# A change to a kernel

A Trainium2 kernel in Tile for eight cores. Each change is traced through the code before it is run; then its result is given, and at the end why.

## The inputs

From the reference program:

~~~python
D_MODEL = 2048
BATCH = 1
SEQ = 512
DEPTH = 1
MEM_LEN = 256
HEAD_DIM = 128
N_CONV_GROUPS = 4
CONV_W = N_CONV_GROUPS * HEAD_DIM
CONV_K = 31
N_FOX_HEADS = 8
FOX_W = N_FOX_HEADS * HEAD_DIM
N_MEM_HEADS = 4
MEM_W = N_MEM_HEADS * HEAD_DIM
MIX_W = CONV_W + FOX_W + MEM_W
Q_BLOCK = 128
EPS = 1e-6
FORGET_BIAS_INIT = 2.0
SPLITS = (
    CONV_W,
    2 * CONV_W,
    3 * CONV_W,
    3 * CONV_W + FOX_W,
    3 * CONV_W + 2 * FOX_W,
    3 * CONV_W + 3 * FOX_W,
    3 * CONV_W + 3 * FOX_W + N_FOX_HEADS,
    3 * CONV_W + 4 * FOX_W + N_FOX_HEADS,
    3 * CONV_W + 4 * FOX_W + N_FOX_HEADS + MEM_W,
)
D_IN = 3 * CONV_W + 4 * FOX_W + N_FOX_HEADS + 2 * MEM_W
kernel_name = "hybrid_conformer_fox_memory_layer"
_drawn_inputs = setup_float32
def setup_float32(seed: int = 0) -> dict:
    key = jax.random.key(0)
    ks = jax.random.split(key, 16)
    n = jax.random.normal
    f32 = jnp.float32
    return {
        "x": n(ks[0], (BATCH, SEQ, D_MODEL), f32),
        "mem": n(ks[1], (BATCH, MEM_LEN, D_MODEL), f32),
        "norm_g": 1.0 + 0.05 * n(ks[2], (DEPTH, D_MODEL), f32),
        "mem_norm_g": 1.0 + 0.05 * n(ks[3], (DEPTH, D_MODEL), f32),
        "w_in": n(ks[4], (DEPTH, D_MODEL, D_IN), f32) * D_MODEL ** -0.5,
        "b_f": FORGET_BIAS_INIT + 0.1 * n(ks[5], (DEPTH, N_FOX_HEADS), f32),
        "conv_w": n(ks[6], (DEPTH, CONV_K, CONV_W), f32) * CONV_K ** -0.5,
        "conv_b": 0.02 * n(ks[7], (DEPTH, CONV_W), f32),
        "conv_ln_g": 1.0 + 0.05 * n(ks[8], (DEPTH, CONV_W), f32),
        "conv_ln_b": 0.02 * n(ks[9], (DEPTH, CONV_W), f32),
        "w_conv_pw": n(ks[10], (DEPTH, CONV_W, CONV_W), f32) * CONV_W ** -0.5,
        "w_mem_kv": n(ks[11], (DEPTH, D_MODEL, 2 * MEM_W), f32) * D_MODEL ** -0.5,
        "w_out": n(ks[12], (DEPTH, MIX_W, D_MODEL), f32) * MIX_W ** -0.5,
        "final_g": 1.0 + 0.05 * n(ks[13], (D_MODEL,), f32),
    }
def setup_float32(seed=0):
    import zlib
    import numpy as np
    out = dict(_drawn_inputs(seed))
    spreads = {}
    factors = {'norm_g': 2.746,
     'mem_norm_g': 8.0,
     'b_f': 52.72,
     'conv_b': 7.977,
     'conv_ln_g': 5.575,
     'conv_ln_b': 36.416}
    for name, (base, spread) in spreads.items():
        noise = np.random.default_rng([zlib.crc32(name.encode()), seed]).standard_normal(out[name].shape)
        drawn = base * np.exp(spread * noise) if base else spread * noise
        out[name] = __import__('jax').numpy.asarray(drawn.astype(out[name].dtype))
    for name, factor in factors.items():
        out[name] = (out[name] * factor).astype(out[name].dtype)
    return out
def setup_inputs():
    return {k: jnp.asarray(v).astype(jnp.bfloat16) for k, v in setup_float32(0).items()}
~~~

## The kernel

This version passes the check below.

~~~python
from concourse import mybir
import concourse.bass as bass
from concourse.libnrt import PhysicalAddress, get_dma_mask_from_physical, logical_to_physical_core_id
BF = mybir.dt.bfloat16
F32 = mybir.dt.float32
I32 = mybir.dt.int32
ALU = mybir.AluOpType
ACTF = mybir.ActivationFunctionType
AX = mybir.AxisListType
ET = mybir.EngineType
EPS = 1e-6
AXES = ("core_a", "core_b", "hbm")
GROUPS = [list(range(8))]
D = 2048
NEG = -1e30
QSCALE = 128.0 ** -0.5
def input_shard_spec():
    return {
        "x": (None, None, AXES),
        "mem": (None, None, AXES),
        "norm_g": (None, AXES),
        "mem_norm_g": (None, AXES),
        "conv_w": (None, None, AXES),
        "conv_b": (None, AXES),
        "w_mem_kv": (None, None, AXES),
        "w_out": (None, None, AXES),
        "final_g": (AXES,),
    }
def kernel(tc, ins, outs):
    nc = tc.nc
    out = outs[0]
    V, A, P, T, SP = nc.vector, nc.scalar, nc.gpsimd, nc.tensor, nc.sync
    SYNC = mybir.DependencyInfo(mybir.DependencyClass.Sync, mybir.DependencyReason.DATA)
    with (
        tc.sbuf_pool(name="sb", bufs=1) as sb,
        tc.sbuf_pool(name="wk", bufs=2) as wk,
        tc.psum_pool(name="pp", bufs=2) as pp,
        tc.psum_pool(name="pm", bufs=4) as pm,
        tc.psum_pool(name="pz", bufs=1) as pz,
        tc.manual_schedule(engines={ET.PE, ET.DVE, ET.Activation}),
    ):
        def st(shape, dt, name):
            return sb.tile(shape, dt, name=name, tag=name)
        def pmt(shape, dt, name):
            return pm.tile(shape, dt, name=name, tag="pm")
        xT = [st([128, 8, 512], BF, f"xT{i}") for i in range(2)]
        s_all = st([128, 8, 6], F32, "s_all")
        memT = [st([128, 8, 256], BF, f"memT{i}") for i in range(2)]
        u_all = st([128, 4, 64], BF, "u_all")
        cg_all = st([128, 4, 64], BF, "cg_all")
        kv_all = st([128, 8, 256], BF, "kv_all")
        mq_all = st([128, 8, 64], BF, "mq_all")
        yf_all = [st([128, 8, 128], BF, f"yf_all{i}") for i in range(4)]
        yc_all = st([128, 4, 8, 64], BF, "yc_all")
        ym_all = st([128, 4, 8, 64], BF, "ym_all")
        z_all = [st([128, 8, 258], BF, f"z_all{b}") for b in range(4)]
        shared = [*xT, s_all, *memT, u_all, cg_all, kv_all, mq_all, *yf_all, yc_all, ym_all, *z_all]
        xr = st([128, 4, 256], BF, "xr")
        SP.dma_start(out=xr[:], in_=ins["x"][0, :, :].rearrange("(b p) c -> p b c", p=128))
        gg = st([128, 4], BF, "gg")
        A.dma_start(out=gg[:, 0:2], in_=ins["norm_g"][0, :].rearrange("(k p) -> p k", p=128))
        mr = st([128, 2, 256], BF, "mr")
        A.dma_start(out=mr[:], in_=ins["mem"][0, :, :].rearrange("(b p) c -> p b c", p=128))
        pid = SP.partition_id()
        w_in = ins["w_in"]
        late, late2, late3 = [], [], []
        def wslice(dst, col, n):
            return SP.dma_start(out=dst, in_=w_in[0, :, bass.ds(col, n)].rearrange("(j p) c -> p j c", p=128))
        def wt(n, name):
            return st([128, 16, n], BF, name)
        w_ab, w_q, w_k, w_v = wt(128, "w_ab"), wt(128, "w_q"), wt(128, "w_k"), wt(130, "w_v")
        w_cg, w_kv, w_mq, w_fg = wt(64, "w_cg"), wt(128, "w_kv"), wt(128, "w_mq"), wt(128, "w_fg")
        w_o = wt(256, "w_o")
        w_pw = st([128, 4, 512], BF, "w_pw")
        cw = st([16, 128], BF, "cw")
        gf = st([128, 256], BF, "gf")
        bf_t = st([128, 1], BF, "bf_t")
        cb_t = st([64, 1], BF, "cb_t")
        lng = st([128, 8], BF, "lng")
        V.memset(cw[:], 0.0)
        cwf = ins["conv_w"][:].flatten()
        wslice(w_ab[:, :, 0:64], pid * 64, 64)
        wslice(w_ab[:, :, 64:128], pid * 64 + 512, 64)
        late.append(wslice(w_q[:], pid * 128 + 1536, 128))
        late.append(wslice(w_k[:], pid * 128 + 2560, 128))
        late.append(wslice(w_v[:, :, 128:129], pid + 4608, 1))
        late.append(wslice(w_v[:, :, 0:128], pid * 128 + 3584, 128))
        late.append(SP.dma_start(out=bf_t[:], in_=ins["b_f"][0:1, bass.ds(pid, 1)].to_broadcast([128, 1])))
        late2.append(SP.dma_start(out=w_kv[:], in_=ins["w_mem_kv"][0, :, :].rearrange("(j p) c -> p j c", p=128)))
        late2.append(wslice(w_cg[:], pid * 64 + 1024, 64))
        late2.append(wslice(w_mq[:], pid * 128 + 5640, 128))
        late2.append(SP.dma_start(out=w_pw[:], in_=ins["w_conv_pw"][0, :, :].rearrange("(p c) o -> p c o", c=4)))
        late3.append(wslice(w_fg[:], pid * 128 + 4616, 128))
        late3.append(SP.dma_start(out=w_o[:, 0:4, :], in_=ins["w_out"][0, 0:512, :].rearrange("(p r) c -> p r c", r=4)))
        late3.append(SP.dma_start(out=w_o[:, 4:16, :], in_=ins["w_out"][0, 512:2048, :].rearrange("(j p) c -> p j c", p=128)))
        def after(group, ev, why):
            for i in group:
                tc.add_manual_dep(i.ins, ev.ins.name, SYNC, reason=why)
        ident = st([128, 128], BF, "ident")
        P.memset(ident[:], 0.0)
        P.affine_select(out=ident[:], in_=ident[:], pattern=[[-1, 128]], compare_op=ALU.not_equal,
                        fill=1.0, base=0, channel_multiplier=1)
        P.dma_start(out=cw[0:15, :], in_=cwf[0:1920].rearrange("(j c) -> j c", c=128))
        P.dma_start(out=cw[15:16, 0:64], in_=cwf[1920:1984].rearrange("(j c) -> j c", c=64))
        P.dma_start(out=gg[:, 2:4], in_=ins["mem_norm_g"][0, :].rearrange("(k p) -> p k", p=128))
        cmask = st([128, 128], BF, "cmask")
        P.memset(cmask[:], 0.0)
        P.affine_select(out=cmask[:], in_=cmask[:], pattern=[[-1, 128]], compare_op=ALU.is_ge,
                        fill=NEG, base=0, channel_multiplier=1)
        P.dma_start(out=cb_t[:], in_=ins["conv_b"][0, :].rearrange("(c o) -> c o", o=1))
        P.dma_start(out=lng[:, 0:4], in_=ins["conv_ln_g"][0, :].rearrange("(p c) -> p c", c=4))
        P.dma_start(out=lng[:, 4:8], in_=ins["conv_ln_b"][0, :].rearrange("(p c) -> p c", c=4))
        P.dma_start(out=gf[:], in_=ins["final_g"][:].rearrange("(o c) -> o c", o=1).to_broadcast([128, 256]))
        onesf = st([128, 128], F32, "onesf")
        V.memset(onesf[:], 1.0)
        mhalf = st([128, 6], F32, "mhalf")
        V.memset(mhalf[:], -0.5)
        warm = st([128, 1], F32, "warm")
        A.activation(warm[:], onesf[:, 0:1], ACTF.Tanh)
        U2 = st([128, 544], BF, "U2")
        V.memset(U2[:], 0.0)
        ones_m = st([128, 128], BF, "ones_m")
        V.memset(ones_m[:], 1.0)
        ones32 = st([1, 512], F32, "ones32")
        V.memset(ones32[:], 1.0)
        id32 = st([128, 128], F32, "id32")
        V.tensor_copy(id32[:], ident[:])
        e2 = st([128, 64], BF, "e2")
        V.tensor_copy(e2[0:64, :], ident[0:64, 0:64])
        V.tensor_copy(e2[64:128, :], ident[64:128, 64:128])
        gT = st([128, 4], F32, "gT")
        V.tensor_copy(gT[:, 0:2], gg[:, 0:2])
        with tc.collective(replica_groups=GROUPS, shared_outs=[t[:] for t in shared], sems=len(shared)) as cc:
            sems = list(cc.sems)
            def bcast(dst, src, **kw):
                sem = sems.pop(0)
                inc = cc.remote_dma_broadcast_einops(dst, src, remote_sem=sem, **kw)
                cc.wait_inc(sem, inc, acquire=[dst])
            ROWS = dict(rearrange="R (a b) (S f) -> S (R a) b f", sizes={"a": 16, "b": 4, "f": 64})
            ssq = st([128, 6], F32, "ssq")
            sqj = st([128, 256], BF, "sqj")
            for b in range(4):
                A.activation(sqj[:], xr[:, b, :], ACTF.Square, accum_out=ssq[:, b:b + 1])
            xg = [st([128, 4, 128], BF, f"xg{kk}") for kk in range(2)]
            for kk in range(2):
                ps_t = pmt([128, 4, 128], BF, f"ps_t{kk}")
                for b in range(4):
                    T.transpose(ps_t[:, b, :], xr[:, b, kk * 128:(kk + 1) * 128], ident[:])
                V.tensor_scalar(xg[kk][:], ps_t[:], gT[:, kk:kk + 1], None, ALU.mult)
            sqk = st([128, 256], BF, "sqk")
            for b in range(2):
                ev = V.tensor_tensor_reduce(out=sqk[:], in0=mr[:, b, :], in1=mr[:, b, :], scale=1.0, scalar=0.0,
                                            op0=ALU.mult, op1=ALU.add, accum_out=ssq[:, 4 + b:5 + b])
            for kk in range(2):
                bcast(xT[kk][:], xg[kk][:].rearrange("p b f -> p (b f)"), repeat="R p f -> S p R f")
                if kk == 0:
                    bcast(s_all[:].bitcast(I32), ssq[:].bitcast(I32), repeat="R p f -> S p R f")
            after(late, ev, "x goes first")
            ps_mt = pmt([128, 2, 256], BF, "ps_mt")
            for kk in range(2):
                for b in range(2):
                    T.transpose(ps_mt[:, kk, b * 128:(b + 1) * 128], mr[:, b, kk * 128:(kk + 1) * 128], ident[:])
            ps_wm = pmt([128, 512], F32, "ps_wm")
            for i in range(11):
                T.matmul(ps_wm[:], lhsT=ones_m[:], rhs=U2[:, 0:512], start=True, stop=True)
            ps_cw = pmt([128, 16], BF, "ps_cw")
            T.transpose(ps_cw[:], cw[:], ident[0:16, 0:16])
            V.tensor_copy(gT[:, 2:4], gg[:, 2:4])
            rc = st([128, 6], F32, "rc")
            V.reduce_sum(rc[:], s_all[:].rearrange("p r f -> p f r"), axis=AX.X)
            V.tensor_scalar(rc[:], rc[:], 1.0 / D, EPS, ALU.mult, ALU.add)
            P.tensor_tensor(out=rc[:], in0=rc[:], in1=mhalf[:], op=ALU.pow)
            dg = st([128, 6, 128], F32, "dg")
            for b in range(6):
                V.tensor_scalar(dg[:, b, :], id32[:], rc[:, b:b + 1], None, ALU.mult)
            mg = [st([128, 256], BF, f"mg{kk}") for kk in range(2)]
            for kk in range(2):
                V.tensor_scalar(mg[kk][:], ps_mt[:, kk, :], gT[:, 2 + kk:3 + kk], None, ALU.mult)
                bcast(memT[kk][:], mg[kk][:], repeat="R p f -> S p R f")
            for b in range(4):
                P.memset(z_all[b][:, 1:8, :].bitcast(I32), 0)
            cwT = st([128, 16], F32, "cwT")
            V.tensor_copy(cwT[:], ps_cw[:])
            taps = st([128, 16, 64], BF, "taps")
            V.tensor_tensor(out=taps[:], in0=e2[:].unsqueeze(1).to_broadcast([128, 16, 64]),
                            in1=cwT[:].unsqueeze(2).to_broadcast([128, 16, 64]), op=ALU.mult)
            def mm(ps, w, src, lo, hi):
                for i in range(lo, hi):
                    kk, r = i // 8, i % 8
                    T.matmul(ps, lhsT=w[:, 2 * r + kk, :], rhs=src[kk][:, r, :], start=(i == 0), stop=(i == 15))
            def proj(w, name, lo=0, hi=16, ps=None):
                if ps is None:
                    ps = pp.tile([128, 512], F32, name=name, tag="pp")
                mm(ps[:], w, xT, lo, hi)
                return ps
            ps_ab = proj(w_ab, "ps_ab", 0, 8)
            ps_R = pmt([128, 512], F32, "ps_R")
            T.matmul(ps_R[:], lhsT=onesf[:], rhs=dg[:, 0:4, :].rearrange("p b f -> p (b f)"), start=True, stop=True)
            R = st([128, 512], F32, "R")
            A.activation(R[:], ps_R[:], ACTF.Copy)
            ps_Rm = pmt([128, 256], F32, "ps_Rm")
            T.matmul(ps_Rm[:], lhsT=onesf[:], rhs=dg[:, 4:6, :].rearrange("p b f -> p (b f)"), start=True, stop=True)
            Rm = st([128, 256], F32, "Rm")
            A.activation(Rm[:], ps_Rm[:], ACTF.Copy)
            proj(w_ab, "ps_ab", 8, 16, ps_ab)
            ab = wk.tile([128, 512], F32, name="ab", tag="g")
            V.tensor_tensor(out=ab[64:128, :], in0=ps_ab[64:128, :], in1=R[64:128, :], op=ALU.mult)
            th = wk.tile([64, 512], F32, name="th", tag="t")
            A.activation(th[:], ab[64:128, :], ACTF.Tanh, scale=0.5)
            V.tensor_tensor(out=ab[0:64, :], in0=ps_ab[0:64, :], in1=R[0:64, :], op=ALU.mult)
            V.scalar_tensor_tensor(out=U2[0:64, 30:542], in0=th[:], scalar=1.0, in1=ab[0:64, :], op0=ALU.add, op1=ALU.mult)
            V.tensor_copy(U2[64:128, 29:541], U2[0:64, 30:542])
            ps = proj(w_q, "ps_q")
            qT = st([128, 512], BF, "qT")
            V.scalar_tensor_tensor(out=qT[:], in0=ps[:], scalar=QSCALE, in1=R[:], op0=ALU.mult, op1=ALU.mult)
            ps_c = pmt([128, 256], F32, "ps_c")
            for jj in range(16):
                for h in range(2):
                    T.matmul(ps_c[h * 64:(h + 1) * 64, :], lhsT=taps[:, jj, :], rhs=U2[:, 2 * jj + h * 256:2 * jj + h * 256 + 256],
                             start=(jj == 0), stop=(jj == 15))
            cb32 = st([64, 1], F32, "cb32")
            V.tensor_copy(cb32[:], cb_t[:])
            u_c = st([64, 512], BF, "u_c")
            for h in range(2):
                ev = V.tensor_scalar(u_c[:, h * 256:(h + 1) * 256], ps_c[h * 64:(h + 1) * 64, :], 0.5, cb32[:, 0:1], ALU.mult, ALU.add)
            bcast(u_all[:], u_c[:], **ROWS)
            after(late2, ev, "u goes first")
            ps = proj(w_k, "ps_k")
            kT = st([128, 512], BF, "kT")
            V.tensor_tensor(out=kT[:], in0=ps[:], in1=R[:], op=ALU.mult)
            v_sb = st([128, 4, 128], BF, "v_sb")
            fz = st([128, 4], F32, "fz")
            bf32 = st([128, 1], F32, "bf32")
            V.tensor_copy(bf32[:], bf_t[:])
            ln32 = st([128, 8], F32, "ln32")
            V.tensor_copy(ln32[:], lng[:])
            ps_v = [pz.tile([128, 2, 129], F32, name=f"ps_v{hb}", tag=f"pz{hb}") for hb in range(2)]
            def vproj(b):
                for i in range(16):
                    kk, r = i // 8, i % 8
                    T.matmul(ps_v[b // 2][:, b % 2, :], lhsT=xT[kk][:, r, b * 128:(b + 1) * 128],
                             rhs=w_v[:, 2 * r + kk, 0:129], start=(i == 0), stop=(i == 15))
            vproj(0)
            vproj(1)
            ps_m = pmt([128, 128], F32, "ps_m")
            for c in range(4):
                T.matmul(ps_m[:, 0:64], lhsT=ones_m[:], rhs=u_all[:, c, :], start=(c == 0), stop=(c == 3))
            for b in range(2):
                A.activation(v_sb[:, b, :], ps_v[0][:, b, 0:128], ACTF.Copy, scale=rc[:, b:b + 1])
            V.tensor_tensor(out=fz[:, 0:2], in0=ps_v[0][:, :, 128], in1=rc[:, 0:2], op=ALU.mult)
            ud = st([128, 4, 64], F32, "ud")
            mu = st([128, 64], F32, "mu")
            usq = st([128, 4, 64], BF, "usq")
            V.tensor_scalar(mu[:], ps_m[:, 0:64], -1.0 / 512, None, ALU.mult)
            V.tensor_tensor(out=ud[:], in0=u_all[:], in1=mu[:].unsqueeze(1).to_broadcast([128, 4, 64]), op=ALU.add)
            V.tensor_tensor(out=usq[:], in0=ud[:], in1=ud[:], op=ALU.mult)
            vproj(2)
            vproj(3)
            for c in range(4):
                T.matmul(ps_m[:, 64:128], lhsT=ones_m[:], rhs=usq[:, c, :], start=(c == 0), stop=(c == 3))
            V.tensor_tensor(out=fz[:, 2:4], in0=ps_v[1][:, :, 128], in1=rc[:, 2:4], op=ALU.mult)
            V.tensor_scalar(fz[:], fz[:], bf32[:, 0:1], None, ALU.add)
            na = st([128, 4], F32, "na")
            V.scalar_tensor_tensor(out=na[:], in0=fz[:], scalar=-1.0, in1=fz[:], op0=ALU.mult, op1=ALU.min)
            rv = st([128, 64], F32, "rv")
            V.tensor_scalar(rv[:], ps_m[:, 64:128], 1.0 / 512, EPS, ALU.mult, ALU.add)
            ee = st([128, 4], F32, "ee")
            A.activation(ee[:], na[:], ACTF.Exp)
            ln = st([128, 4], F32, "ln")
            A.activation(ln[:], ee[:], ACTF.Ln, bias=1.0)
            A.activation(rv[:], rv[:], ACTF.Ln)
            for b in range(2, 4):
                A.activation(v_sb[:, b, :], ps_v[1][:, b - 2, 0:128], ACTF.Copy, scale=rc[:, b:b + 1])
            A.activation(rv[:], rv[:], ACTF.Exp, scale=-0.5)
            lf = st([128, 4], F32, "lf")
            V.scalar_tensor_tensor(out=lf[:], in0=fz[:], scalar=0.0, in1=ln[:], op0=ALU.min, op1=ALU.subtract)
            ps_kv = pp.tile([128, 256], F32, name="ps_kv", tag="pp")
            mm(ps_kv[:], w_kv, memT, 0, 16)
            ps_f = pmt([1, 512], F32, "ps_f")
            for b in range(4):
                T.transpose(ps_f[:, b * 128:(b + 1) * 128], lf[:, b:b + 1], id32[:])
            kv = st([128, 256], BF, "kv")
            ev = V.tensor_tensor(out=kv[:], in0=ps_kv[:], in1=Rm[:], op=ALU.mult)
            bcast(kv_all[:], kv[:], repeat="R p f -> S p R f")
            after(late3, ev, "keys go first")
            crow = st([1, 512], F32, "crow")
            V.tensor_tensor_scan(out=crow[:], data0=ones32[:], data1=ps_f[:], initial=0.0, op0=ALU.mult, op1=ALU.add)
            ps_cg = pp.tile([128, 256], F32, name="ps_cg", tag="pp")
            for i in range(16):
                kk, r = i // 8, i % 8
                for h in range(2):
                    T.matmul(ps_cg[h * 64:(h + 1) * 64, :], lhsT=w_cg[:, 2 * r + kk, :], rhs=xT[kk][:, r, h * 256:(h + 1) * 256],
                             start=(i == 0), stop=(i == 15))
            cbc = st([128, 512], F32, "cbc")
            P.partition_broadcast(cbc[:], crow[:])
            cg = st([64, 512], BF, "cg")
            for h in range(2):
                V.tensor_tensor(out=cg[:, h * 256:(h + 1) * 256], in0=ps_cg[h * 64:(h + 1) * 64, :],
                                in1=R[h * 64:(h + 1) * 64, h * 256:(h + 1) * 256], op=ALU.mult)
            bcast(cg_all[:], cg[:], **ROWS)
            V.tensor_tensor(out=ud[:], in0=ud[:], in1=rv[:].unsqueeze(1).to_broadcast([128, 4, 64]), op=ALU.mult)
            V.tensor_tensor(out=ud[:], in0=ud[:], in1=ln32[:, 0:4].unsqueeze(2).to_broadcast([128, 4, 64]), op=ALU.mult)
            V.tensor_tensor(out=ud[:], in0=ud[:], in1=ln32[:, 4:8].unsqueeze(2).to_broadcast([128, 4, 64]), op=ALU.add)
            ut = st([128, 4, 64], F32, "ut")
            A.activation(ut[:], ud[:], ACTF.Tanh, scale=0.5)
            us = st([128, 4, 64], BF, "us")
            PT = st([128, 4, 512], BF, "PT")
            nm = st([128, 4], F32, "nm")
            rl = st([128, 4], F32, "rl")
            pes = [None] * 4
            def scores(qb):
                n = (qb + 1) * 128
                ps_s = pmt([128, 512], F32, f"ps_s{qb}")
                T.matmul(ps_s[:, 0:n], lhsT=qT[:, qb * 128:n], rhs=kT[:, 0:n], start=True, stop=False)
                T.matmul(ps_s[:, qb * 128:n], lhsT=ident[:], rhs=cmask[:], start=False, stop=True)
                s_sb = wk.tile([128, 512], F32, name="s_sb", tag="s_sb", bufs=4)
                V.tensor_tensor_reduce(out=s_sb[:, 0:n], in0=ps_s[:, 0:n], in1=cbc[:, 0:n], scale=1.0, scalar=-3.0e38,
                                       op0=ALU.subtract, op1=ALU.max, accum_out=nm[:, qb:qb + 1])
                V.tensor_scalar(nm[:, qb:qb + 1], nm[:, qb:qb + 1], -1.0, None, ALU.mult)
                pe = wk.tile([128, 512], BF, name="pe", tag="pe", bufs=4)
                A.activation(pe[:, 0:n], s_sb[:, 0:n], ACTF.Exp, bias=nm[:, qb:qb + 1], accum_out=rl[:, qb:qb + 1])
                pes[qb] = pe
            def normp(qb):
                n = (qb + 1) * 128
                V.reciprocal(rl[:, qb:qb + 1], rl[:, qb:qb + 1])
                V.tensor_scalar(pes[qb][:, 0:n], pes[qb][:, 0:n], rl[:, qb:qb + 1], 0.5, ALU.mult, ALU.mult)
            def probsT(qb):
                n = (qb + 1) * 128
                ps_p = pmt([128, 4, 128], BF, f"ps_p{qb}")
                for kb in range(qb + 1):
                    T.transpose(ps_p[:, kb, :], pes[qb][:, kb * 128:(kb + 1) * 128], ident[:])
                V.tensor_copy(PT[:, 0:qb + 1, qb * 128:n], ps_p[:, 0:qb + 1, :])
            def rgate(src, name):
                t = st([128, 4, 64], F32, "t" + name)
                A.activation(t[:], src, ACTF.Tanh, scale=0.5)
                s_ = st([128, 4, 64], F32, "s" + name)
                V.scalar_tensor_tensor(out=s_[:], in0=t[:], scalar=1.0, in1=src, op0=ALU.add, op1=ALU.mult)
                return s_
            ps = proj(w_mq, "ps_mq", 0, 8)
            V.scalar_tensor_tensor(out=us[:], in0=ut[:], scalar=1.0, in1=ud[:], op0=ALU.add, op1=ALU.mult)
            scores(0)
            scores(1)
            proj(w_mq, "ps_mq", 8, 16, ps)
            mq = st([128, 512], BF, "mq")
            V.tensor_tensor(out=mq[:], in0=ps[:], in1=R[:], op=ALU.mult)
            bcast(mq_all[:], mq[:], rearrange="R p (S f) -> S p R f", sizes={"f": 64})
            scores(2)
            scores(3)
            normp(0)
            normp(1)
            mv = st([128, 2, 4, 128], BF, "mv")
            ps_vt = pz.tile([128, 2, 4, 128], BF, name="ps_vt", tag="pz0")
            for mb in range(2):
                for h in range(4):
                    T.transpose(ps_vt[:, mb, h, :], kv_all[:, 4 + h, mb * 128:(mb + 1) * 128], ident[:])
            ps_w = pz.tile([128, 4, 64], F32, name="ps_w", tag="pz1")
            for co in range(4):
                for ci in range(4):
                    T.matmul(ps_w[:, co, :], lhsT=w_pw[:, ci, co::4], rhs=us[:, ci, :], start=(ci == 0), stop=(ci == 3))
            ps = proj(w_fg, "ps_fg", 0, 2)
            nm2 = st([128, 2], F32, "nm2")
            rl2 = st([128, 2], F32, "rl2")
            pe2 = st([128, 2, 256], BF, "pe2")
            PTm = st([128, 2, 2, 128], BF, "PTm")
            ps_ms = pmt([128, 2, 256], F32, "ps_ms")
            for h in range(4):
                t = h % 2
                T.matmul(ps_ms[t * 64:(t + 1) * 64, h // 2, :], lhsT=mq_all[:, h, :], rhs=kv_all[:, h, :], start=True, stop=True)
            V.reduce_max(nm2[:], ps_ms[:], axis=AX.X)
            V.tensor_scalar(nm2[:], nm2[:], -QSCALE, None, ALU.mult)
            for i in range(2):
                A.activation(pe2[:, i, :], ps_ms[:, i, :], ACTF.Exp, scale=QSCALE, bias=nm2[:, i:i + 1], accum_out=rl2[:, i:i + 1])
            normp(2)
            normp(3)
            proj(w_fg, "ps_fg", 2, 7, ps)
            probsT(0)
            probsT(1)
            V.reciprocal(rl2[:], rl2[:])
            for i in range(2):
                V.tensor_scalar(pe2[:, i, :], pe2[:, i, :], rl2[:, i:i + 1], 0.5, ALU.mult, ALU.mult)
            A.activation(mv[:], ps_vt[:], ACTF.Copy)
            proj(w_fg, "ps_fg", 7, 10, ps)
            probsT(2)
            probsT(3)
            sgc = rgate(cg_all[:], "gc")
            y_c = st([128, 4, 64], BF, "y_c")
            V.scalar_tensor_tensor(out=y_c[:], in0=ps_w[:], scalar=0.25, in1=sgc[:], op0=ALU.mult, op1=ALU.mult)
            bcast(yc_all[:], y_c[:], repeat="R p c f -> S p c R f")
            proj(w_fg, "ps_fg", 10, 13, ps)
            ps_mp = pmt([128, 2, 2, 128], BF, "ps_mp")
            for i in range(2):
                for mb in range(2):
                    T.transpose(ps_mp[:, mb, i, :], pe2[:, i, mb * 128:(mb + 1) * 128], ident[:])
            A.activation(PTm[:], ps_mp[:], ACTF.Copy)
            sgm = rgate(mq_all[:, 4:8, :], "gm")
            proj(w_fg, "ps_fg", 13, 16, ps)
            fg = wk.tile([128, 512], F32, name="fg", tag="g")
            ft = wk.tile([128, 512], F32, name="ft", tag="t")
            for h in range(2):
                sl = slice(h * 256, (h + 1) * 256)
                V.tensor_tensor(out=fg[:, sl], in0=ps[:, sl], in1=R[:, sl], op=ALU.mult)
                A.activation(ft[:, sl], fg[:, sl], ACTF.Tanh, scale=0.5)
            ps_o = pmt([128, 512], F32, "ps_o")
            y_f = st([128, 512], BF, "y_f")
            for qb in range(4):
                sl = slice(qb * 128, (qb + 1) * 128)
                for kb in range(qb + 1):
                    T.matmul(ps_o[:, sl], lhsT=v_sb[:, kb, :], rhs=PT[:, kb, sl], start=(kb == 0), stop=(kb == qb))
            ps_om = pmt([128, 4, 64], F32, "ps_om")
            for h in range(4):
                for mb in range(2):
                    T.matmul(ps_om[:, h, :], lhsT=mv[:, mb, h, :], rhs=PTm[:, mb, h // 2, (h % 2) * 64:(h % 2) * 64 + 64],
                             start=(mb == 0), stop=(mb == 1))
            y_m = st([128, 4, 64], BF, "y_m")
            ps_z = [pz.tile([128, 256], F32, name=f"ps_z{i}", tag=f"pz{i}") if i < 2 else
                    pp.tile([128, 256], F32, name=f"ps_z{i}", tag="pp") for i in range(4)]
            def zrow(b, src, base, first, last):
                for c in range(4):
                    T.matmul(ps_z[b][:], lhsT=src[:, c, 2 * b:2 * b + 2, :].rearrange("p r f -> p (r f)"),
                             rhs=w_o[:, base + c, :], start=(first and c == 0), stop=(last and c == 3))
            def zres(b):
                T.matmul(ps_z[b][:], lhsT=ident[:], rhs=xr[:, b, :], start=True, stop=False)
            zres(0)
            zrow(0, yc_all, 0, False, False)
            zres(1)
            zrow(1, yc_all, 0, False, False)
            zres(2)
            zrow(2, yc_all, 0, False, False)
            for h in range(2):
                sl = slice(h * 256, (h + 1) * 256)
                V.tensor_tensor(out=fg[:, sl], in0=fg[:, sl], in1=ps_o[:, sl], op=ALU.mult)
                if h == 0:
                    V.tensor_tensor(out=y_m[:], in0=ps_om[:], in1=sgm[:], op=ALU.mult)
                    bcast(ym_all[:], y_m[:], repeat="R p c f -> S p c R f")
            for qb in range(4):
                sl = slice(qb * 128, (qb + 1) * 128)
                V.scalar_tensor_tensor(out=y_f[:, sl], in0=ft[:, sl], scalar=1.0, in1=fg[:, sl], op0=ALU.add, op1=ALU.mult)
                bcast(yf_all[qb][:], y_f[:, sl], repeat="R p f -> S p R f")
            A.activation(warm[:], onesf[:, 0:1], ACTF.Sqrt)
            zres(3)
            zrow(3, yc_all, 0, False, False)
            def zfox(b):
                for r in range(8):
                    T.matmul(ps_z[b][:], lhsT=yf_all[b][:, r, :], rhs=w_o[:, 4 + r, :], start=False, stop=(r == 7))
            def zout(b):
                zj = wk.tile([128, 256], BF, name="zj", tag="zj")
                A.activation(zj[:], ps_z[b][:], ACTF.Square, accum_out=z_all[b][:, 0, 256:258].bitcast(F32))
                V.tensor_tensor(out=z_all[b][:, 0, 0:256], in0=ps_z[b][:], in1=gf[:], op=ALU.mult)
            zsem = [sems.pop(0) for _ in range(4)]
            epst = st([128, 1], F32, "epst")
            V.memset(epst[:], EPS)
            def block(b):
                zrow(b, ym_all, 12, False, False)
                zfox(b)
                zout(b)
                for arm in tc.SwitchCoreId([ET.Pool], n=256):
                    rank = arm.logical % 8
                    base = arm.logical - rank
                    phys = [logical_to_physical_core_id(base + r, arm.node_id_4 & 1, trn_type="TRN2") for r in range(8)]
                    masks = [get_dma_mask_from_physical(p, phys[0]) for p in phys]
                    to = PhysicalAddress.from_phys(phys[0])
                    if rank == 0:
                        cc.wait_inc(zsem[b], sum(m.bit_count() for m in masks[1:]), acquire=[z_all[b][:]])
                    else:
                        cc.remote_dma(z_all[b][:, rank, :].bitcast(I32), z_all[b][:, 0, :].bitcast(I32), remote_sem=zsem[b],
                                      pid=to.pnc, routing_id=to.rid, dma_engine_mask=masks[rank])
            obs, sds = [], []
            def scale(b):
                s1 = wk.tile([128, 1], F32, name="s1", tag="s1", bufs=4)
                V.reduce_sum(s1[:], z_all[b][:, :, 256:258].bitcast(F32).rearrange("p r o -> p (r o)"), axis=AX.X)
                A.activation(s1[:], s1[:], ACTF.Sqrt, scale=1.0 / D, bias=epst[:])
                sds.append(s1)
            def final(b):
                V.reciprocal(sds[b][:], sds[b][:])
                ob = wk.tile([128, 8, 256], BF, name="ob", tag="ob", bufs=4)
                V.tensor_scalar(ob[:], z_all[b][:, :, 0:256], sds[b][:, 0:1], None, ALU.mult)
                obs.append(ob)
            block(0)
            block(1)
            scale(0)
            final(0)
            block(2)
            scale(1)
            final(1)
            block(3)
            scale(2)
            final(2)
            scale(3)
            final(3)
            with tc.If(pid == 0):
                for b in range(4):
                    SP.dma_start(out=out[0, b * 128:(b + 1) * 128, :], in_=obs[b][:].rearrange("p r c -> p (r c)"))
~~~

## The check

Each version is built for the chip and then run in the instruction-level simulator with its race detector on. The run must end, and the outputs must be finite and agree with the reference within bounds. A version can fail by a data race, a semaphore race, a deadlock, NaN or inf, wrong values, a read of memory that it has not written, or a refusal by the build. The simulator fills memory that was never written with NaN and refuses most reads of bytes that still belong to an earlier tile. Tile gives a tile its slot at its first write; tiles of one tag take their slots in the order in which the code first writes them, while other ready work may be reordered; a deadlock over slots is found when the kernel is built. The race detector takes semaphore waits and drains, with what follows from them, as order. Queue order serves between TensorE's matmuls and transposes, except in the row-tile case below; on another engine it does not order a compute instruction's write after an earlier compute instruction's read, whatever the distance. It also counts as data races, when nothing orders them, two engines on one PSUM bank and 32-partition quadrant, reads included; two matmuls from different row tiles of one tiling mode into one bank and quadrant; and two Pool instructions in which different Q7 cores both read or both write the same 16 partitions, the cores being counted from each operand's start partition. A wait on an engine's compute instruction covers its earlier compute instructions. Most reads of SBUF or PSUM bytes last written under another tensor's name are refused, padding included.

## Change 1, to the kernel above

~~~diff
--- before.py
+++ after.py
@@ -63,7 +63,7 @@
         A.dma_start(out=mr[:], in_=ins["mem"][0, :, :].rearrange("(b p) c -> p b c", p=128))
         pid = SP.partition_id()
         w_in = ins["w_in"]
-        late, late2, late3 = [], [], []
+        late, late2, late3, late4 = [], [], [], []
         def wslice(dst, col, n):
             return SP.dma_start(out=dst, in_=w_in[0, :, bass.ds(col, n)].rearrange("(j p) c -> p j c", p=128))
         def wt(n, name):
@@ -82,17 +82,22 @@
         wslice(w_ab[:, :, 0:64], pid * 64, 64)
         wslice(w_ab[:, :, 64:128], pid * 64 + 512, 64)
         late.append(wslice(w_q[:], pid * 128 + 1536, 128))
+        late.append(SP.dma_start(out=gg[:, 2:4], in_=ins["mem_norm_g"][0, :].rearrange("(k p) -> p k", p=128)))
         late.append(wslice(w_k[:], pid * 128 + 2560, 128))
+        late.append(SP.dma_start(out=cb_t[:], in_=ins["conv_b"][0, :].rearrange("(c o) -> c o", o=1)))
         late.append(wslice(w_v[:, :, 128:129], pid + 4608, 1))
         late.append(wslice(w_v[:, :, 0:128], pid * 128 + 3584, 128))
         late.append(SP.dma_start(out=bf_t[:], in_=ins["b_f"][0:1, bass.ds(pid, 1)].to_broadcast([128, 1])))
+        late.append(SP.dma_start(out=lng[:, 0:4], in_=ins["conv_ln_g"][0, :].rearrange("(p c) -> p c", c=4)))
+        late.append(SP.dma_start(out=lng[:, 4:8], in_=ins["conv_ln_b"][0, :].rearrange("(p c) -> p c", c=4)))
         late2.append(SP.dma_start(out=w_kv[:], in_=ins["w_mem_kv"][0, :, :].rearrange("(j p) c -> p j c", p=128)))
         late2.append(wslice(w_cg[:], pid * 64 + 1024, 64))
         late2.append(wslice(w_mq[:], pid * 128 + 5640, 128))
         late2.append(SP.dma_start(out=w_pw[:], in_=ins["w_conv_pw"][0, :, :].rearrange("(p c) o -> p c o", c=4)))
         late3.append(wslice(w_fg[:], pid * 128 + 4616, 128))
-        late3.append(SP.dma_start(out=w_o[:, 0:4, :], in_=ins["w_out"][0, 0:512, :].rearrange("(p r) c -> p r c", r=4)))
-        late3.append(SP.dma_start(out=w_o[:, 4:16, :], in_=ins["w_out"][0, 512:2048, :].rearrange("(j p) c -> p j c", p=128)))
+        late4.append(SP.dma_start(out=w_o[:, 0:4, :], in_=ins["w_out"][0, 0:512, :].rearrange("(p r) c -> p r c", r=4)))
+        late4.append(SP.dma_start(out=w_o[:, 4:16, :], in_=ins["w_out"][0, 512:2048, :].rearrange("(j p) c -> p j c", p=128)))
+        late4.append(SP.dma_start(out=gf[:], in_=ins["final_g"][:].rearrange("(o c) -> o c", o=1).to_broadcast([128, 256])))
         def after(group, ev, why):
             for i in group:
                 tc.add_manual_dep(i.ins, ev.ins.name, SYNC, reason=why)
@@ -102,15 +107,10 @@
                         fill=1.0, base=0, channel_multiplier=1)
         P.dma_start(out=cw[0:15, :], in_=cwf[0:1920].rearrange("(j c) -> j c", c=128))
         P.dma_start(out=cw[15:16, 0:64], in_=cwf[1920:1984].rearrange("(j c) -> j c", c=64))
-        P.dma_start(out=gg[:, 2:4], in_=ins["mem_norm_g"][0, :].rearrange("(k p) -> p k", p=128))
         cmask = st([128, 128], BF, "cmask")
         P.memset(cmask[:], 0.0)
         P.affine_select(out=cmask[:], in_=cmask[:], pattern=[[-1, 128]], compare_op=ALU.is_ge,
                         fill=NEG, base=0, channel_multiplier=1)
-        P.dma_start(out=cb_t[:], in_=ins["conv_b"][0, :].rearrange("(c o) -> c o", o=1))
-        P.dma_start(out=lng[:, 0:4], in_=ins["conv_ln_g"][0, :].rearrange("(p c) -> p c", c=4))
-        P.dma_start(out=lng[:, 4:8], in_=ins["conv_ln_b"][0, :].rearrange("(p c) -> p c", c=4))
-        P.dma_start(out=gf[:], in_=ins["final_g"][:].rearrange("(o c) -> o c", o=1).to_broadcast([128, 256]))
         onesf = st([128, 128], F32, "onesf")
         V.memset(onesf[:], 1.0)
         mhalf = st([128, 6], F32, "mhalf")
@@ -130,7 +130,7 @@
         V.tensor_copy(e2[64:128, :], ident[64:128, 64:128])
         gT = st([128, 4], F32, "gT")
         V.tensor_copy(gT[:, 0:2], gg[:, 0:2])
-        with tc.collective(replica_groups=GROUPS, shared_outs=[t[:] for t in shared], sems=len(shared)) as cc:
+        with tc.collective(replica_groups=GROUPS, shared_outs=[t[:] for t in shared], sems=len(shared) + 4) as cc:
             sems = list(cc.sems)
             def bcast(dst, src, **kw):
                 sem = sems.pop(0)
@@ -184,6 +184,8 @@
             taps = st([128, 16, 64], BF, "taps")
             V.tensor_tensor(out=taps[:], in0=e2[:].unsqueeze(1).to_broadcast([128, 16, 64]),
                             in1=cwT[:].unsqueeze(2).to_broadcast([128, 16, 64]), op=ALU.mult)
+            cbc = st([128, 512], F32, "cbc")
+            P.partition_broadcast(cbc[:, 0:8], ones32[0:1, 0:8])
             def mm(ps, w, src, lo, hi):
                 for i in range(lo, hi):
                     kk, r = i // 8, i % 8
@@ -276,34 +278,37 @@
             V.scalar_tensor_tensor(out=lf[:], in0=fz[:], scalar=0.0, in1=ln[:], op0=ALU.min, op1=ALU.subtract)
             ps_kv = pp.tile([128, 256], F32, name="ps_kv", tag="pp")
             mm(ps_kv[:], w_kv, memT, 0, 16)
-            ps_f = pmt([1, 512], F32, "ps_f")
-            for b in range(4):
-                T.transpose(ps_f[:, b * 128:(b + 1) * 128], lf[:, b:b + 1], id32[:])
             kv = st([128, 256], BF, "kv")
             ev = V.tensor_tensor(out=kv[:], in0=ps_kv[:], in1=Rm[:], op=ALU.mult)
             bcast(kv_all[:], kv[:], repeat="R p f -> S p R f")
             after(late3, ev, "keys go first")
+            ps_cg = pp.tile([128, 256], F32, name="ps_cg", tag="pp")
+            def cgmm(lo, hi):
+                for i in range(lo, hi):
+                    kk, r = i // 8, i % 8
+                    for h in range(2):
+                        T.matmul(ps_cg[h * 64:(h + 1) * 64, :], lhsT=w_cg[:, 2 * r + kk, :], rhs=xT[kk][:, r, h * 256:(h + 1) * 256],
+                                 start=(i == 0), stop=(i == 15))
+            cgmm(0, 5)
+            ps_f = pmt([1, 512], F32, "ps_f")
+            for b in range(4):
+                T.transpose(ps_f[:, b * 128:(b + 1) * 128], lf[:, b:b + 1], id32[:])
+            cgmm(5, 16)
             crow = st([1, 512], F32, "crow")
             V.tensor_tensor_scan(out=crow[:], data0=ones32[:], data1=ps_f[:], initial=0.0, op0=ALU.mult, op1=ALU.add)
-            ps_cg = pp.tile([128, 256], F32, name="ps_cg", tag="pp")
-            for i in range(16):
-                kk, r = i // 8, i % 8
-                for h in range(2):
-                    T.matmul(ps_cg[h * 64:(h + 1) * 64, :], lhsT=w_cg[:, 2 * r + kk, :], rhs=xT[kk][:, r, h * 256:(h + 1) * 256],
-                             start=(i == 0), stop=(i == 15))
-            cbc = st([128, 512], F32, "cbc")
             P.partition_broadcast(cbc[:], crow[:])
-            cg = st([64, 512], BF, "cg")
-            for h in range(2):
-                V.tensor_tensor(out=cg[:, h * 256:(h + 1) * 256], in0=ps_cg[h * 64:(h + 1) * 64, :],
-                                in1=R[h * 64:(h + 1) * 64, h * 256:(h + 1) * 256], op=ALU.mult)
-            bcast(cg_all[:], cg[:], **ROWS)
             V.tensor_tensor(out=ud[:], in0=ud[:], in1=rv[:].unsqueeze(1).to_broadcast([128, 4, 64]), op=ALU.mult)
             V.tensor_tensor(out=ud[:], in0=ud[:], in1=ln32[:, 0:4].unsqueeze(2).to_broadcast([128, 4, 64]), op=ALU.mult)
             V.tensor_tensor(out=ud[:], in0=ud[:], in1=ln32[:, 4:8].unsqueeze(2).to_broadcast([128, 4, 64]), op=ALU.add)
             ut = st([128, 4, 64], F32, "ut")
             A.activation(ut[:], ud[:], ACTF.Tanh, scale=0.5)
             us = st([128, 4, 64], BF, "us")
+            cg = st([64, 512], BF, "cg")
+            for h in range(2):
+                V.tensor_tensor(out=cg[:, h * 256:(h + 1) * 256], in0=ps_cg[h * 64:(h + 1) * 64, :],
+                                in1=R[h * 64:(h + 1) * 64, h * 256:(h + 1) * 256], op=ALU.mult)
+            V.scalar_tensor_tensor(out=us[:], in0=ut[:], scalar=1.0, in1=ud[:], op0=ALU.add, op1=ALU.mult)
+            bcast(cg_all[:], cg[:], **ROWS)
             PT = st([128, 4, 512], BF, "PT")
             nm = st([128, 4], F32, "nm")
             rl = st([128, 4], F32, "rl")
@@ -337,12 +342,20 @@
                 V.scalar_tensor_tensor(out=s_[:], in0=t[:], scalar=1.0, in1=src, op0=ALU.add, op1=ALU.mult)
                 return s_
             ps = proj(w_mq, "ps_mq", 0, 8)
-            V.scalar_tensor_tensor(out=us[:], in0=ut[:], scalar=1.0, in1=ud[:], op0=ALU.add, op1=ALU.mult)
+            ps_w = pz.tile([128, 4, 64], F32, name="ps_w", tag="pz1")
+            for co in range(4):
+                for ci in range(4):
+                    T.matmul(ps_w[:, co, :], lhsT=w_pw[:, ci, co::4], rhs=us[:, ci, :], start=(ci == 0), stop=(ci == 3))
             scores(0)
             scores(1)
+            sgc = rgate(cg_all[:], "gc")
+            y_c = st([128, 4, 64], BF, "y_c")
+            V.scalar_tensor_tensor(out=y_c[:], in0=ps_w[:], scalar=0.25, in1=sgc[:], op0=ALU.mult, op1=ALU.mult)
+            bcast(yc_all[:], y_c[:], repeat="R p c f -> S p c R f")
             proj(w_mq, "ps_mq", 8, 16, ps)
             mq = st([128, 512], BF, "mq")
-            V.tensor_tensor(out=mq[:], in0=ps[:], in1=R[:], op=ALU.mult)
+            ev = V.tensor_tensor(out=mq[:], in0=ps[:], in1=R[:], op=ALU.mult)
+            after(late4, ev, "queries go first")
             bcast(mq_all[:], mq[:], rearrange="R p (S f) -> S p R f", sizes={"f": 64})
             scores(2)
             scores(3)
@@ -353,10 +366,6 @@
             for mb in range(2):
                 for h in range(4):
                     T.transpose(ps_vt[:, mb, h, :], kv_all[:, 4 + h, mb * 128:(mb + 1) * 128], ident[:])
-            ps_w = pz.tile([128, 4, 64], F32, name="ps_w", tag="pz1")
-            for co in range(4):
-                for ci in range(4):
-                    T.matmul(ps_w[:, co, :], lhsT=w_pw[:, ci, co::4], rhs=us[:, ci, :], start=(ci == 0), stop=(ci == 3))
             ps = proj(w_fg, "ps_fg", 0, 2)
             nm2 = st([128, 2], F32, "nm2")
             rl2 = st([128, 2], F32, "rl2")
@@ -378,21 +387,17 @@
             V.reciprocal(rl2[:], rl2[:])
             for i in range(2):
                 V.tensor_scalar(pe2[:, i, :], pe2[:, i, :], rl2[:, i:i + 1], 0.5, ALU.mult, ALU.mult)
+            sgm = rgate(mq_all[:, 4:8, :], "gm")
             A.activation(mv[:], ps_vt[:], ACTF.Copy)
             proj(w_fg, "ps_fg", 7, 10, ps)
             probsT(2)
             probsT(3)
-            sgc = rgate(cg_all[:], "gc")
-            y_c = st([128, 4, 64], BF, "y_c")
-            V.scalar_tensor_tensor(out=y_c[:], in0=ps_w[:], scalar=0.25, in1=sgc[:], op0=ALU.mult, op1=ALU.mult)
-            bcast(yc_all[:], y_c[:], repeat="R p c f -> S p c R f")
             proj(w_fg, "ps_fg", 10, 13, ps)
             ps_mp = pmt([128, 2, 2, 128], BF, "ps_mp")
             for i in range(2):
                 for mb in range(2):
                     T.transpose(ps_mp[:, mb, i, :], pe2[:, i, mb * 128:(mb + 1) * 128], ident[:])
             A.activation(PTm[:], ps_mp[:], ACTF.Copy)
-            sgm = rgate(mq_all[:, 4:8, :], "gm")
             proj(w_fg, "ps_fg", 13, 16, ps)
             fg = wk.tile([128, 512], F32, name="fg", tag="g")
             ft = wk.tile([128, 512], F32, name="ft", tag="t")
@@ -426,12 +431,11 @@
             zrow(1, yc_all, 0, False, False)
             zres(2)
             zrow(2, yc_all, 0, False, False)
+            V.tensor_tensor(out=y_m[:], in0=ps_om[:], in1=sgm[:], op=ALU.mult)
+            bcast(ym_all[:], y_m[:], repeat="R p c f -> S p c R f")
             for h in range(2):
                 sl = slice(h * 256, (h + 1) * 256)
                 V.tensor_tensor(out=fg[:, sl], in0=fg[:, sl], in1=ps_o[:, sl], op=ALU.mult)
-                if h == 0:
-                    V.tensor_tensor(out=y_m[:], in0=ps_om[:], in1=sgm[:], op=ALU.mult)
-                    bcast(ym_all[:], y_m[:], repeat="R p c f -> S p c R f")
             for qb in range(4):
                 sl = slice(qb * 128, (qb + 1) * 128)
                 V.scalar_tensor_tensor(out=y_f[:, sl], in0=ft[:, sl], scalar=1.0, in1=fg[:, sl], op0=ALU.add, op1=ALU.mult)
@@ -447,6 +451,7 @@
                 A.activation(zj[:], ps_z[b][:], ACTF.Square, accum_out=z_all[b][:, 0, 256:258].bitcast(F32))
                 V.tensor_tensor(out=z_all[b][:, 0, 0:256], in0=ps_z[b][:], in1=gf[:], op=ALU.mult)
             zsem = [sems.pop(0) for _ in range(4)]
+            zloc = [sems.pop(0) for _ in range(4)]
             epst = st([128, 1], F32, "epst")
             V.memset(epst[:], EPS)
             def block(b):
@@ -463,7 +468,10 @@
                         cc.wait_inc(zsem[b], sum(m.bit_count() for m in masks[1:]), acquire=[z_all[b][:]])
                     else:
                         cc.remote_dma(z_all[b][:, rank, :].bitcast(I32), z_all[b][:, 0, :].bitcast(I32), remote_sem=zsem[b],
-                                      pid=to.pnc, routing_id=to.rid, dma_engine_mask=masks[rank])
+                                      pid=to.pnc, routing_id=to.rid, dma_engine_mask=masks[rank], local_sem=zloc[b])
+                        if b == 3:
+                            for i in range(4):
+                                cc.wait_inc(zloc[i], masks[rank].bit_count(), acquire_for_writing=[z_all[i][:, 0, :]], block_collective=True)
             obs, sds = [], []
             def scale(b):
                 s1 = wk.tile([128, 1], F32, name="s1", tag="s1", bufs=4)
@@ -477,12 +485,12 @@
                 obs.append(ob)
             block(0)
             block(1)
+            block(2)
             scale(0)
             final(0)
-            block(2)
+            block(3)
             scale(1)
             final(1)
-            block(3)
             scale(2)
             final(2)
             scale(3)
~~~

### Trace

1. Hunks in diff order.
 - `late4` list added.
 - DMAs for `gg[:, 2:4]`, `cb_t`, both `lng` halves move from Pool to SP in `late`; `w_o` and `gf` go to `late4`.
 - Pool copies of those DMAs removed.
 - `sems=len(shared) + 4`.
 - `cbc` is created earlier, with a small `partition_broadcast` into `cbc[:, 0:8]`.
 - `ps_cg` (tag pp) starts before `ps_f` (tag pm), split 5/11; `cg`, its bcast and `us` are reordered.
 - `ps_w` (pz1), `sgc`, `y_c` and the yc bcast move up around `scores(0)`/`scores(1)`; `late4` hangs on `mq`.
 - `sgm` moves before `mv`; `y_m` moves ahead of the `fg` loop.
 - `zloc` semaphores: `local_sem=zloc[b]`, with four waits when `b == 3`.
 - `block(2)` and `block(3)` each move one place earlier.

2. Semaphore count. `shared` holds 2 + 1 + 2 + 4 + 4 + 2 + 4 = 19 tensors. Broadcast pops: xT 2, s_all 1, memT 2, u, kv, cg, mq, yc, ym 6, yf 4, so 15. `zsem` takes 4 (19) and `zloc` 4 (23). The list has 19 + 4 = 23. Every core pops in the same traced order, so moving the yc bcast before the mq bcast renames semaphores identically everywhere. This closes.

3. Moved loads and their gates. Could a gate sit behind its own reader? `late` waits for the second `tensor_tensor_reduce` of `mr`. Vector reads `gg[:, 2:4]` in `V.tensor_copy(gT[:, 2:4], gg[:, 2:4])`, after that instruction. `cb_t` is read by `cb32` and `lng` by `ln32`, both later. `w_o` and `gf` wait for `mq`; their first readers are `zrow(0, ...)` and `zout(0)`, far below. `mq` needs `w_mq` (late2, gated on `u_c`), `R` and `xT`, none of them in late4. SP's order late, late2, late3, late4 follows gates reached in that order on Vector.

4. One tile is only partly late: `gg`. `V.tensor_copy(gT[:, 0:2], gg[:, 0:2])` precedes the gate, while the DMA into `gg[:, 2:4]` follows it. If the read waited for the whole tile, Vector would wait on a DMA that waits on a later Vector instruction. The columns are bytes 0-3 and 4-7 of each partition, disjoint, and the copy's own bytes come from the Activation queue's ungated DMA. No true dependence exists; a cycle would need tracking coarser than the access. The printed code does not show that granularity, so a small risk remains.

5. Legality of moved DMAs. All are bf16 to bf16 without transpose or accumulate. The Trainium skill's DMA page restricts casts and accumulates to the Pool queue, plain copies to neither. `gg[:, 2:4]` is 256 two-byte runs and `gf` is 128 rows of 512 B, far under 65,535 descriptors per engine. Closed.

6. The early `partition_broadcast(cbc[:, 0:8], ones32[0:1, 0:8])`. Who wrote `ones32`? `V.memset(ones32[:], 1.0)`, earlier and under that name. The result is [128, 8] f32. The later broadcast from `crow` overwrites all 512 columns. Do two Pool writes clash? Both outputs start at partition 0, so core k writes 16k..16k+15 in each; both inputs are on partition 0. Tile also sees the overlapping write. `scores` reads `cbc[:, 0:n]` after the second broadcast. No stale 1.0 survives.

7. PE order around `ps_cg`. pp has two slots: ab, q, k, kv, cg, mq, fg, z2, z3. `ps_cg` follows `ps_k`'s slot, freed by `kT`; `ps_mq` takes `ps_kv`'s, freed by `kv`. First writes keep that order, since `cgmm(0, 5)` still precedes `ps_mq`. The transposes into `ps_f` lie in a pm bank, so no start flag there touches the `ps_cg` bits. In `cgmm`, i=0 starts, i=4 ends the first call, i=5 resumes with start False, i=15 stops. h=0 writes quadrants 0-1 and h=1 quadrants 2-3, so each start clears only its own half. All 128 rows are used, so there are no differing row tiles.

8. Could Vector and PE now wait on each other? PE: kv, cg 0-4, `ps_f`, cg 5-15, mq 0-7, `ps_w`, scores. Vector: `kv`, `crow`, three `ud` operations, `cg`, `us`, then scores. `crow` needs `ps_f`; `cg` needs all of `ps_cg`, which PE issues without needing `crow`. `us` needs `ut` from Activation, which needs `ud`. Then `ps_w` has `us` and `w_pw`. `scores(0)` needs `cbc`, from Pool after `crow`. Every edge points backward.

9. `ps_w` takes pz1 after `ps_v[1]`, whose last readers are `fz[:, 2:4]` and the `v_sb` copies for b=2,3, all earlier. Its four groups are sequential in one bank: the start of co=1 clears bits but not the finished data of co=0, as the PSUM page of the Trainium skill states for `first_mm`. `y_c` reads after co=3 completes, and `ps_z1` in the same slot comes later. The pm order (f, s0..s3, ms, p0..) is unchanged.

10. Cross-core waits. `sgc` now stalls Vector and Activation for `cg_all` from all cores before `mq`. Each core sends `cg` after its own `us`-era work, requiring only u, x and memory data. No core needs `mq` or `yc` before sending `cg`, so there is no cycle. `sgm` waits for `mq_all`, already awaited by `ps_ms`. Moving `y_m` up needs `ps_om` and `sgm`, both done earlier; its bank has no PE writer then.

11. `zloc`. Rank r≠0 sends block b with `local_sem=zloc[b]`, a separate semaphore per block. At b=3 it waits for i=0..3 with `masks[rank].bit_count()`. Can different increments meet one wait? One DMA per semaphore, on one core, no clear. Is the threshold right? The receiver sums `m.bit_count()` per sender into `zsem`, so one increment per engine in the mask is the convention; the local side taking the same is consistent, though its body is not printed. Rank 0 sends nothing and waits on no `zloc`, so it does not hang.

12. Does the write-acquire of `z_all[i][:, 0, :]` conflict? No instruction writes there afterward. `scale(0)` and `final(0)` precede `block(3)`; `scale(1)` and later follow it, and at worst wait for the switch. That switch depends on `zout(3)`, ahead of `scale(1)` on both engines. The waits need only that this core's own sends have finished with their source, which no receiver blocks.

13. Reordered blocks. Vector does `zout(2)` before `scale(0)`. `zj` has two slots: the third `zj` reuses the first, written only by Activation, tracked by Tile. `ps_z2` and `ps_z3` have separate banks. `z_all[b]` on rank 0 is still acquired by the wait on `zsem[b]` in `block(b)`, before each `scale(b)`. On other ranks slots 1-7 are memset zeros and slot 0 is `zout`'s data, so the roots are finite.

14. Weighing. Values are unchanged, as only order and queue moved. The riskiest new access is the gated DMA into `gg[:, 2:4]` beside the early read of `gg[:, 0:2]`; disjoint columns close it, and `gT[:, 2:4]` is read after the gate. Second is the `zloc` threshold, consistent with the `zsem` count. No fault is established, so the forecast is a pass, with residual doubt in builder behaviour not printed.

Verdict before the run: it passes the check (chance of passing: 81 in 100).

### Result

The version passed the check.

## Why change 1 passed

A near version failed with a semaphore race:

~~~text
concourse.bass_interp.WorkerRaceCondition: Worker process crashed during simulation: 2 (exit code 1), 3 (exit code 1), 4 (exit code 1), 5 (exit code 1), 6 (exit code 1), 7 (exit code 1), 8 (exit code 1)
Worker 2 raised bass_rust.SemaphoreRace: Pool (I-4479) clears semaphore 120:collective_19_88 from 16 to 0 but is not ordered after these increments of it, which may then land after it:
Pool (I-829) (incremented it to 16)
(The other workers' errors are in this exception's `raised`, and on stderr.)
~~~

From that version to this one:

~~~diff
--- before.py
+++ after.py
@@ -470,4 +470,7 @@
                         cc.remote_dma(z_all[b][:, rank, :].bitcast(I32), z_all[b][:, 0, :].bitcast(I32), remote_sem=zsem[b],
                                       pid=to.pnc, routing_id=to.rid, dma_engine_mask=masks[rank], local_sem=zloc[b])
+                        if b == 3:
+                            for i in range(4):
+                                cc.wait_inc(zloc[i], masks[rank].bit_count(), acquire_for_writing=[z_all[i][:, 0, :]], block_collective=True)
             obs, sds = [], []
             def scale(b):
~~~

The easiest place to break was the new local semaphores. On ranks other than 0, each block's send carries `local_sem=zloc[b]`, an increment that lands when the send has finished with its source. Something on that core must order that increment before the semaphore is cleared.

The near version keeps `local_sem=zloc[b]` but lacks the four waits. Workers 2 to 8 crashed; the printed error is worker 2's: Pool (I-4479) clears semaphore 120 from 16 to 0, "not ordered after" the increment by Pool (I-829). That increment comes from one of the `zloc` sends: the two versions differ only in the waits, the waits name no other semaphore, and adding them removed the race. The near version announces no count for `zloc`, so the wait at the end of a Tile kernel, which covers announced counts, does not cover these increments either. The first worker is not listed, which fits rank 0, the arm that sends nothing.

The passing version adds, at `b == 3`, `cc.wait_inc(zloc[i], masks[rank].bit_count(), ..., block_collective=True)` for i = 0 to 3. A plain `wait_inc` only declares that a count will arrive and executes nothing; with `block_collective=True` it runs as a Pool wait. The clear is also on Pool, so each of the four increments is ordered before it. The clear's own line is not in the kernel text; the message places it on Pool. No run shown tells whether plain announced counts would also have been waited for before the clear.

On a chip. No chip run of this version is shown, and a pass in the simulator leaves that open.

The trace in hindsight. The forecast was right. Step 11 decided it, but only in part: it checked one DMA per semaphore and the threshold, then dismissed the real hazard. It asks "Can different increments meet one wait?" and answers "no clear"; the near run shows Pool clearing such a semaphore from 16 to 0, so the waits are what make the version safe. Step 12 treats them as ordinary waits and does not name `block_collective=True` as the part that runs on Pool. Step 11's threshold rested on an unprinted body, and step 4's doubt about tracking within `gg` on builder behaviour; the pass settles both for the simulator. Step 14 ranks the `gg` columns above the semaphores; the near version's failure was at the semaphores.

To carry over. When a change gives a remote send a `local_sem`, check that every sending core runs a wait for the full count of each such semaphore, here `block_collective=True` on Pool, before the collective's semaphores are cleared.
